# A change to a kernel

A Trainium2 kernel in raw Bass. Each change is traced through the code before it is run; then its result is given, and at the end why.

## The inputs

From the reference program:

~~~python
D_MODEL = 1024
BATCH = 1
SEQ = 1024
DEPTH = 2
DEC_BATCH = 8
DEC_SEQ = 4
PAST_LEN = 2048
PAGE_SIZE = 128
N_MIXERS = 2
N_MLA_LAYERS = (DEPTH + 1) // 2
N_RWKV_LAYERS = DEPTH // 2
N_META = 16
D_FF = 4 * D_MODEL
RMS_EPS = 1e-6
NEG_INF = -1e30
MLA_HEADS = 8
QK_NOPE = 128
QK_ROPE = 64
V_HEAD = 128
Q_LORA = 3 * D_MODEL // 8
KV_LORA = D_MODEL // 4
ROPE_THETA = 10000.0
ATTN_SCALE = (QK_NOPE + QK_ROPE) ** -0.5
Q_BLOCK = 128
RWKV_HEAD = 64
RWKV_HEADS = D_MODEL // RWKV_HEAD
DECAY_LORA = 64
AAA_LORA = 64
GATE_LORA = 128
GN_EPS = 64e-5
kernel_name = 'mla_rwkv7_hybrid_step'
~~~

The reference program's inputs, by name, type and shape:

~~~text
x_prompt: float32 [1, 1024, 1024]
x_sample: float32 [8, 4, 1024]
cache_kv_latent: float32 [1, 160, 128, 256]
cache_k_rope: float32 [1, 160, 128, 64]
state_wkv: float32 [1, 8, 16, 64, 64]
state_shift: float32 [1, 8, 1024]
page_table: int32 [8, 16]
meta_tokens: float32 [16, 1024]
norm_mix: float32 [2, 1024]
norm_ffn: float32 [2, 1024]
norm_final: float32 [1024]
mla_w_qkv_a: float32 [1, 1024, 704]
mla_q_a_norm: float32 [1, 384]
mla_kv_a_norm: float32 [1, 256]
mla_w_q_b: float32 [1, 384, 1536]
mla_w_kv_b: float32 [1, 256, 2048]
mla_w_o: float32 [1, 1024, 1024]
rwkv_mu: float32 [1, 6, 1024]
rwkv_w_r: float32 [1, 1024, 1024]
rwkv_w_k: float32 [1, 1024, 1024]
rwkv_w_v: float32 [1, 1024, 1024]
rwkv_w_o: float32 [1, 1024, 1024]
rwkv_decay_w0: float32 [1, 1024]
rwkv_decay_w1: float32 [1, 1024, 64]
rwkv_decay_w2: float32 [1, 64, 1024]
rwkv_a_w0: float32 [1, 1024]
rwkv_a_w1: float32 [1, 1024, 64]
rwkv_a_w2: float32 [1, 64, 1024]
rwkv_g_w1: float32 [1, 1024, 128]
rwkv_g_w2: float32 [1, 128, 1024]
rwkv_k_k: float32 [1, 1024]
rwkv_k_a: float32 [1, 1024]
rwkv_r_k: float32 [1, 16, 64]
rwkv_ln_w: float32 [1, 1024]
rwkv_ln_b: float32 [1, 1024]
ffn_w_up: float32 [2, 1024, 4096]
ffn_w_down: float32 [2, 4096, 1024]
~~~

## The kernel

This version passes the check below. Parts that the changes do not touch are left out, as marked.

~~~python
from contextlib import ExitStack
import concourse.bass as bass
from concourse import mybir
F32 = mybir.dt.float32
F32R = mybir.dt.float32r
I32 = mybir.dt.int32
ALU = mybir.AluOpType
ACT = mybir.ActivationFunctionType
AX = mybir.AxisListType.X
P = 128
D = 1024
KT = D // P
# ... lines 13 to 16 left out
T = NP + ND
# ... lines 18 to 33 left out
RH, RN = 16, 64
# ... lines 35 to 47 left out
    at, out = 0, {}
# ... lines 49 to 67 left out
    def add(self, ins, by=1):
# ... lines 69 to 75 left out
        self.eng, self.banks, self.filled, self.drained = eng, banks, Tally(filled), drained
# ... lines 77 to 83 left out
    def wait_drained(self, back=0):
        self.eng.wait_ge(self.drained, self.filled.value(back))
# ... lines 86 to 88 left out
    def wait(self, eng, chunk, n=None):
        eng.wait_ge(self.sem, chunk * self.per + (self.per if n is None else n))
class Drain:
    def __init__(self, eng, banks, filled, drained):
        self.eng, self.banks, self.filled, self.drained = eng, banks, filled, Tally(drained)
# ... lines 94 to 99 left out
    def do(self, ins, tally=None):
        self.last = self.order if tally is None else tally
        self.last.add(ins)
    def settle(self):
        self.eng.wait_ge(self.last.sem, self.last.value())
def program(nc, A, O):
    ctx = ExitStack()
    with ctx:
# ... lines 108 to 115 left out
        hT = sb("hT", [P, KT, T])
# ... lines 117 to 121 left out
        ARENA = BASE + NMIXTAB - NEARLY
# ... lines 123 to 145 left out
        arena = sb("arena", [P, ARENA])
# ... lines 147 to 161 left out
        def tab(name, rows=P):
# ... lines 163 to 214 left out
        wo = [Carve(past_at + at * NPG * (KVL + ROPE))(n, D) for at, n in ((2, 3), (0, 5))]
# ... lines 216 to 222 left out
        w_dn = [f(2, D) for _ in range(2)]
        relu = [f(384) for _ in range(4)]
        w_fin, fin = f(D), f(NT, 8)
# ... lines 226 to 237 left out
        shift_out = stage[1][0:9, KT * P:KT * P + D]
        zT = nT
        zx = Carve()
        w_lora = zx(D)
        AR = [zx(8, 2, P)]
        Bt, Kt, rate = [zx(8, P) for _ in range(3)]
# ... lines 244 to 251 left out
        wo2_23 = Carve(q.at)(2, D)
        AR.append(q(8, 2, P))
        wo2_456 = Carve(q.at)(3, D)
        P1, SA, XT = q(512), q(512), q(1024)
        DD, TT = q(512), q(512)
        prod = DD
        w_gate = q(D)
        assert q.at <= UP0 - KT * T
        lnw, lnb = q(D), q(D)
        S, Sm = q(8, P), q(8, P)
        vt = [q(D), std[:, 0:D]]
        Btok, Ktok = q(D), q(D)
# ... lines 264 to 270 stand in the diff
        assert q.at - xe_at >= D
        bonus_rows = q(P)
        assert q.at <= BASE
        mix_late = Carve(BASE)(NMIXTAB - NEARLY)
# ... lines 275 to 281 stand in the diff
        coef = [small[:, (5 + i) * 16:(6 + i) * 16] for i in range(2)]
        gc = small[:, 7 * 16:7 * 16 + P]
        ka1 = small[:, 7 * 16 + P:7 * 16 + P + 8]
        def heads(t, w, n=8):
            return t.rearrange("p (h w) -> p h w", h=n, w=w)
        def mixtab(rows, at, n):
            return mix_early[0:rows, at:at + n] if at < NEARLY else mix_late[0:rows, at - NEARLY:at - NEARLY + n]
        def mix(name, rows=P):
            at, n = MIXTAB[name]
            return mixtab(rows, at, n)
        P1_tail, SA_tail = [t.rearrange("p k t -> p (k t)") for t in (cum, kk)]
        def packed(t):
            return t.rearrange("p k t -> p (k t)").rearrange("p (k n) -> p k n", n=RN)
# ... lines 295 to 301 stand in the diff
        mixe_n, mixw_n = 4 * 16, 3 * 16
        out_n = 4 * 16
        yout = Carve()(NT, D)
# ... lines 305 to 307 left out
        v_filled, v_drained = sem("v_filled"), sem("v_drained")
# ... lines 309 to 334 left out
        coef_b, y_b, zt_b = Beat(sem("bonus_factors")), Beat(sem("outputs_ready")), Beat(sem("z_turned"))
# ... lines 336 to 341 left out
        ka_b, e32_b, x4_b, x5_b, xt_b, kf_b = [Beat(sem("key_factor_rest"))] + [Beat(sem(n), k) for n, k in (("blocks_of_32", 2), ("spread_16", 2), ("spread_32", 2), ("spread_turned", 2), ("key_factors", 1))]
# ... lines 343 to 352 left out
        v_d = nc.dram_tensor("v_scratch", (NT, P, D), F32).ap()
# ... lines 354 to 356 left out
        def meet(eng, here):
            here.add(eng.drain())
            here.n += 4
            eng.wait_ge(meet_s, here.n)
        def arrive(eng, here):
            here.add(eng.drain())
# ... lines 363 to 365 left out
        def _(pe):
# ... lines 367 to 371 left out
            def mm(out, lhsT, rhs, first, last, group=False):
                return pe.matmul(out, lhsT, rhs, start=first, stop=last, skip_group_check=group)
# ... lines 374 to 376 left out
            def turn(out, src, rows):
                return pe.transpose(out, src, ident[0:rows, 0:rows])
# ... lines 379 to 485 left out
            with pe.Fori(0, H // 2) as i:
# ... lines 487 to 498 left out
                for hh in range(2):
# ... lines 500 to 519 left out
                    if hh == 1:
                        wkv_t.add(pe.drain())
# ... lines 522 to 573 left out
            def score(b, n, piece, turned_at):
                ra.wait_drained(ra.filled.n - turned_at)
# ... lines 576 to 598 left out
            def values(n, turned_at):
                ra.wait_drained(ra.filled.n - turned_at)
# ... lines 601 to 607 left out
                pe.drain().then_inc(page_used, 1)
                return rv.filled.n
            def fold(n, values_at):
                rv.wait_drained(rv.filled.n - values_at)
# ... lines 612 to 615 left out
            for n in range(DB + 1):
# ... lines 617 to 631 left out
                if back:
                    values_at = values(n - 1, probs_at)
# ... lines 634 to 662 left out
            def feed(layer, between):
# ... lines 664 to 669 left out
                def pair(par, between=None):
                    lo_t.expect()
                    pe.wait_ge(hi_s, lo_t.value())
                    for n, (at, w) in enumerate(PIECES):
                        pe.wait_ge(nlo_s, split_at + n + 1)
                        for k in range(2):
                            cols = slice(k * P, (k + 1) * P)
# ... lines 677 to 682 left out
                    for n, (at, w) in enumerate(PIECES):
                        pe.wait_ge(u_s, u_t.value(4 - 2 * n))
                        for k in range(KT):
                            cols = slice(k * P, (k + 1) * P)
# ... lines 687 to 725 left out
            def through(tally):
                tally.add(pe.drain())
# ... lines 728 to 742 left out
            pe.drain().then_inc(lora_used, 1)
            mark["shift"] = ra.filled.n
            for half in range(2):
                b = ra.bank()
                for k in range(4):
                    ins = turn(b[0:9, k * P:(k + 1) * P], nT[:, 4 * half + k, NP - 1:T:DS], P)
# ... lines 749 to 766 left out
            def key_sums(c, w):
                sq_b.wait(pe, c)
                rv.done(sums_by_head(rv.bank(), w))
# ... lines 770 to 779 left out
            def big(m, token_major, between=None):
                for blk in range(4):
                    hi, lo = w_hi[blk % 2], w_lo[blk % 2]
                    pe.wait_ge(wlo_s, 4 * m + blk + 1)
                    for p, (at, w) in enumerate(PIECES):
# ... lines 785 to 799 left out
                        else:
                            for m_ in range(2):
                                cols = slice(m_ * P, (m_ + 1) * P)
                                b = ra.bank()
                                for k in range(KT):
                                    mm(b[:, 0:w], hi[:, k, cols], x_hi[:, k, at:at + w], k == 0, False)
                                    mm(b[:, 0:w], hi[:, k, cols], x_lo[:, k, at:at + w], False, False)
                                    ins = mm(b[:, 0:w], lo[:, k, cols], x_hi[:, k, at:at + w], False, k == KT - 1)
# ... lines 808 to 820 left out
            def first_chunk(blk, p):
# ... lines 822 to 825 left out
                if (blk, p) == (2, 0):
                    key_sums(0, P)
                if (blk, p) == (2, 2):
                    key_scales(0, P)
# ... lines 830 to 838 stand in the diff
                            ins = turn(b[0:w, k * P:(k + 1) * P], src[:, 4 * half + k, 0:w], P)
                        ra.done(ins)
            def bonus_sums(c, w):
                bonus_b.wait(pe, c)
                ra.done(sums_by_head(ra.bank(), w))
            def turn_bonus(w, summed_at):
                apart(a_drained, ra.filled.value(ra.filled.n - summed_at))
                b = ra.bank(free=ra.filled.n - summed_at <= 3)
                ra.done(turn(b[0:w, 0:P], bonus_rows[:, 0:w], P))
            def keep_busy(ring):
                b = ring.bank()
                mm(b[:, 0:2 * P], ident, table[:, 0:2 * P], True, True)
            def gates(c, w):
                gc_b.wait(pe, c)
                for at, n in GATES:
                    b = rv.bank()
                    rv.done(mm(b[0:w, 0:n], gc[:, 0:w], w_gate[:, at:at + n], True, True))
            def turn_z(c, w, out):
                z_b.wait(pe, c)
                for half in range(2):
                    b = ra.bank()
                    for k in range(4):
                        ct = 4 * half + k
                        ins = turn(b[:, k * w:(k + 1) * w], out[0:w, ct * P:(ct + 1) * P], w)
                    ra.done(ins)
            def on_halves(src, cts, right, n):
                pair = [rv.bank(ahead=1), rv.bank(free=True)][::-1]
                ends = []
                for j, ct in enumerate(cts):
                    for z in range(2):
                        rows = slice(z * RN, (z + 1) * RN)
                        ends.append(mm(pair[z][:, j * n:(j + 1) * n], src[rows, ct, :], right(rows, ct), True, True))
                for ins in ends[-2:]:
                    rv.done(ins)
            def before_keys(c, ar):
                b_b.wait(pe, c)
                for d in range(2):
                    on_halves(Bt, range(4 * d, 4 * d + 4), lambda rows, ct: ar[rows, ct, 0, :], P)
            def tail_halves(src, cts, right, n):
# ... lines 878 to 880 left out
                for j, ct in enumerate(cts):
                    for z in range(2):
                        rows = slice(z * RN, (z + 1) * RN)
                        ends.append(mm(pair[z][0:w, j * n * w:(j + 1) * n * w].rearrange("p (a w) -> p a w", a=n),
                                       src[rows, ct, 0:w], right(rows, ct), True, True))
                for ins in ends[-2:]:
                    rv.done(ins)
            def before_keys_tail(ar):
                b_b.wait(pe, 8)
                for d in range(2):
                    tail_halves(Bt, range(4 * d, 4 * d + 4), lambda rows, ct: ar[rows, ct, 0:1, 0:TAIL], 1)
            def b_with_r(d, ar):
                on_halves(Bt, range(4 * d, 4 * d + 4), lambda rows, ct: ar[rows, ct, 1, :], P)
            def k_with_both(d, n, ar):
                on_halves(Kt, range(4 * d + 2 * n, 4 * d + 2 * n + 2),
                          lambda rows, ct: ar[rows, ct, :, :].rearrange("p a w -> p (a w)"), 2 * P)
            def narrow(ring, drained):
                apart(ring.drained, ring.filled.value(min(ring.filled.n - drained, 3)))
# ... lines 899 to 958 stand in the diff
                def first_sums(d):
                    s_b.wait(pe, c)
                    b = ra.bank()
                    for k in range(4):
                        mm(b[:, k * P:(k + 1) * P], ar[:, 4 * d + k, 0, :], Sm[:, 4 * d + k, :], k == 0, False, True)
                    for j in range(8):
                        h = 8 * d + j
                        ins = mm(b[:, j * RN:(j + 1) * RN], NR[:, j * 2 * P:j * 2 * P + P],
                                 v[:, h * RN:(h + 1) * RN], False, j == 7, True)
                    ra.done(ins)
                def finals(d, taken, stated):
                    keep_busy(ra)
# ... lines 971 to 977 stand in the diff
                    taken()
                    ra.wait_drained(ra.filled.n - sa_at)
                    b = rv.bank()
                    for k in range(4):
                        ct = 4 * d + k
                        mm(b[:, k * P:(k + 1) * P], Btok[:, ct * P:(ct + 1) * P], SA[:, k * P:(k + 1) * P], True, False)
                        ins = mm(b[:, k * P:(k + 1) * P], Ktok[:, ct * P:(ct + 1) * P], v[:, ct * P:(ct + 1) * P], False, True)
                    rv.done(ins)
                    stated()
                    b = ra.bank()
                    for k in range(4):
                        mm(b[:, k * P:(k + 1) * P], ar[:, 4 * d + k, 1, :], Sm[:, 4 * d + k, :], k == 0, False, True)
                    for j in range(8):
                        h = 8 * d + j
                        mm(b[:, j * RN:(j + 1) * RN], RR[:, j * P:(j + 1) * P], SA[:, j * RN:(j + 1) * RN], False, False, True)
                        ins = mm(b[:, j * RN:(j + 1) * RN], NR[:, j * 2 * P + P:j * 2 * P + 2 * P], v[:, h * RN:(h + 1) * RN],
                                 False, j == 7, True)
                    ra.done(ins)
                def nothing():
# ... lines 997 to 1024 stand in the diff
            with pe.Fori(0, 3) as i:
                ra.filled.enter(i, 56)
# ... lines 1027 to 1031 left out
            chunk(7, 1, 3, wn=TAIL)
# ... lines 1033 to 1038 left out
            tail_halves(Bt, range(8), lambda rows, ct: ar[rows, ct, 1:2, 0:w], 1)
            bk_b.wait(pe, c)
            for d in range(2):
                tail_halves(Kt, range(4 * d, 4 * d + 4), lambda rows, ct: ar[rows, ct, :, 0:w], 2)
            mark["tail_masked"] = rv.filled.n
            bonus_sums(c, w)
            bonus_at = ra.filled.n
            turn_b_k(c, w)
            mark["tail_tokens"] = ra.filled.n
            turn_bonus(w, bonus_at)
            gates(7, P)
# ... lines 1050 to 1058 left out
            turned_at = ra.filled.n
            pe.wait_ge(s_done, 1)
            both = [ra.bank(ahead=1), ra.bank(free=True)][::-1]
            def seen_by(ct, n):
                cols = both[ct // 4][:, (ct % 4) * 2 * w:(ct % 4 + 1) * 2 * w]
                return cols.rearrange("p (a t) -> p a t", a=2)[:, :, seqs[n]]
# ... lines 1065 to 1076 left out
            turn_z(7, P, Y[1])
# ... lines 1078 to 1104 left out
            def change(n):
                b = rv.bank()
                for ct in range(8):
                    for z, rows in enumerate(halves_of):
                        cols = slice((2 * ct + z) * RN, (2 * ct + z + 1) * RN)
                        out = b[rows, ct * RN:(ct + 1) * RN]
                        if n == 0:
                            mm(out, Btok[0:NMETA, cols], SA_tail[0:NMETA, cols], True, False)
                            ins = mm(out, Ktok[0:NMETA, cols], v[0:NMETA, cols], False, True)
                        else:
                            at = 32 * ((n - 1) % 4)
                            ins = mm(out, keys_4[(n - 1) // 4][at:at + 2 * DS, cols], values_4[(n - 1) // 4][at:at + 2 * DS, cols],
# ... lines 1117 to 1166 left out
        def _(sp):
# ... lines 1168 to 1214 left out
            def gather(first, n):
                with sp.Fori(0, n) as j:
# ... lines 1217 to 1220 left out
                    for dst, src in ((at[:, 0:KVL], src_l), (at[:, KVL:], src_r)):
                        sp.dma_start(dst, src).then_inc(gather_s, 16)
# ... lines 1223 to 1340 left out
            def load_state(n):
                src = A["state_wkv"][0, n].rearrange("(c z) v k -> z v c k", z=2)
# ... lines 1343 to 1371 left out
            y_b.wait(sp, 8)
# ... lines 1373 to 1393 left out
        def _(pool):
# ... lines 1395 to 1419 left out
            def store_block(n):
                par, blk, t = n % 2, n % 4, stg_t[n % 2]
                pool.wait_ge(a_drained, mark["blocks"][n])
                if n >= 8:
                    src = stage[par].rearrange("p (t n) -> p t n", n=256)
                    cols = slice(blk * 256, (blk + 1) * 256)
# ... lines 1426 to 1429 left out
                for m_ in range(2):
                    src = stage[par][:, m_ * T:(m_ + 1) * T]
# ... lines 1432 to 1471 left out
            def chunk(c, par, finish=True, prepare=True, wn=P):
                if prepare:
                    scale_keys(c + 1, wn)
                if finish:
                    y_b.wait(pool, c - 1)
# ... lines 1477 to 1517 left out
            y_b.wait(pool, 7)
# ... lines 1519 to 1533 left out
            for t in range(NT):
                w = P if t < 8 else TAIL
                pool.wait_ge(fin_sq, 2 * t + 1)
                pool.tensor_scalar(fin[0:w, t, 2:3], fin[0:w, t, 0:1], 1.0 / D, EPS, ALU.mult, ALU.add).then_inc(fin_e, 1)
        @block.scalar
        def _(act):
# ... lines 1540 to 1543 left out
            def take(dst, rows, cols, view=None):
                b = ring.bank()[0:rows, 0:cols]
                lane.do(act.copy(dst, b if view is None else view(b)), ring.drained)
# ... lines 1547 to 1611 left out
            with act.Fori(0, H // 2) as i:
                ring.drained.enter(i, 2 * (8 + ATT_A))
                exp_t.enter(i, 2 * NQ)
                for hh in range(2):
# ... lines 1616 to 1625 left out
                    def turn(n_):
                        q = Q_ORDER[n_]
                        for j in range(0, q + 1, 4):
                            n = min(4, q + 1 - j)
                            take(pT[n_ % 2][0:QT, j * QT:(j + n) * QT], QT, n * QT)
# ... lines 1631 to 1639 left out
                ring.drained.leave(4, "act heads")
# ... lines 1641 to 1768 left out
            for at, w in PIECES:
                b = ring.bank()
                act.activation(lora[0:64, at:at + w], b[0:64, 0:w], ACT.Tanh)
                lane.do(act.copy(lora[64:P, at:at + w], b[64:P, 0:w]), ring.drained)
# ... lines 1773 to 1775 left out
            def signal(ins, beat):
                ins.then_inc(beat.sem, 1)
            def both_rates(c, w):
                for half in range(2):
                    for dst, row in ((sw, R_DW0), (rate, R_AW0)):
                        b = ring.bank()
                        for k in range(4):
                            ct = 4 * half + k
                            ins = act.activation(dst[:, ct, 0:w], b[:, k * w:(k + 1) * w], ACT.Sigmoid,
                                                 bias=prm[:, ct, row:row + 1])
                        lane.do(ins, ring.drained)
                        if half == 1:
                            signal(act.drain(), sw_b if dst is sw else rate_b)
            def lora_columns(c, w):
                signal(act.copy(lc[:, 0:w], lora[:, bass.ds(c * P, w)]), lc_b)
            def square_keys(c, w):
                kk_b.wait(act, c)
                signal(act.activation(kx[:, :, 0:w], kk[:, :, 0:w], ACT.Square), sq_b)
            def norms(c, w):
                clamp_b.wait(act, c)
                signal(act.activation(kn_sum[:, 0:w], kn_sum[:, 0:w], ACT.Sqrt), root_b)
            def decays(c, w, last=False):
# ... lines 1798 to 1801 left out
                signal(act.activation(pinv[:, :, 0:w], cum[:, :, 0:w], ACT.Exp, scale=W_SCALE), dec_b)
            def decays_before(c, w):
                cumx_b.wait(act, c)
                signal(act.activation(sw[:, :, 0:w], sw[:, :, 0:w], ACT.Exp, scale=-W_SCALE), decx_b)
            def diagonals(c, ma):
                m_b.wait(act, c)
                for i in range(4):
                    rows = slice(32 * i, 32 * i + 32)
                    act.copy(DD[rows, :].rearrange("p (h w) -> p h w", h=RH),
                             ma[rows, :].rearrange("p (h w) -> p h w", h=RH)[:, :, 32 * i:32 * i + 32])
                signal(act.drain(), diag_b)
            def diagonals_tail():
                m_b.wait(act, 8)
                act.copy(heads(DD, 32, RH)[0:32], heads(M_tail, TAIL, RH)[0:32, :, 0:32])
                act.copy(heads(DD, 32, RH)[32:TAIL, :, 0:16], heads(M_tail, TAIL, RH)[32:TAIL, :, 32:TAIL])
                signal(act.drain(), diag_b)
            def spread_tail():
                low_b.wait(act, 8)
                act.wait_ge(zero_s, 3)
# ... lines 1821 to 1828 stand in the diff
                take(bonus_rows[:, 0:w], P, w)
            def bonus_factors(par, w):
                take(coef[par][0:w, 0:RH].rearrange("p (j g z) -> p g j z", j=2, g=4), w, P,
                     lambda b: b.rearrange("p (g n) -> p g n", g=4)[:, :, 0:4].rearrange("p g (j z) -> p g j z", j=2))
                signal(act.drain(), coef_b)
            def quadrants(dst, w, src):
                for i in range(4):
                    rows = slice(32 * i, 32 * i + 32)
                    at = 32 * i % w
                    ins = act.copy(heads(dst, w)[rows, :, at:at + 32], heads(src, 32)[rows, :, :])
# ... lines 1839 to 1869 stand in the diff
                    ka_b.wait(act, 0)
                for ct in range(8):
                    ins = act.activation(kx[:, ct, 0:w], rate[:, ct, 0:w], ACT.Identity, bias=ka1[:, ct:ct + 1],
                                         scale=prm[:, ct, R_KA:R_KA + 1])
                signal(ins, kf_b)
            def squares(c, w, out):
                signal(act.copy(gc[:, 0:w], gate[:, bass.ds(c * P, w)]), gc_b)
                yc_b.wait(act, c)
                signal(act.activation(pinv[0:w].rearrange("p k t -> p (k t)"), out[0:w, :], ACT.Square), ysq_b)
            def deviations(c, w):
                var_b.wait(act, c)
                signal(act.activation(var[0:w, :], var[0:w, :], ACT.Sqrt, bias=eps[0:w, 1:2], scale=1.0 / RN), ystd_b)
            def take_z(dst, w):
                for half in range(2):
                    take(dst[:, 4 * half:4 * half + 4, :], P, 4 * w, lambda b: b.rearrange("p (k w) -> p k w", k=4))
            def z_to_store(c):
                if not isinstance(c, int) or c > 0:
                    z_out.wait(act, c - 1)
                take_z(zbuf, P)
                signal(act.drain(), zt_b)
# ... lines 1890 to 1943 stand in the diff
                    lora_columns(0, P)
                    both_rates(0, P)
# ... lines 1946 to 1980 left out
                        b = ring.bank()
                        lane.do(act.activation(gate[:, at:at + w], b[:, 0:w], ACT.Sigmoid), ring.drained)
# ... lines 1983 to 1988 stand in the diff
                for u in range(2):
                    chunk(i * 2 + (u + 1), 1 - u)
                ring.drained.leave(3, "act chunks")
            chunk(7, 1, wn=TAIL)
            bonus_out(TAIL)
            tokens(TAIL)
            bonus_factors(0, TAIL)
            squares(7, P, Y[1])
# ... lines 1997 to 2004 left out
            for dst in (P1_tail, SA_tail, Y[0]):
                for half in range(2):
                    take(dst[0:TAIL, half * 512:(half + 1) * 512], TAIL, 512)
            signal(act.drain(), y_b)
            def new_out(n):
                take(state_0 if n == 0 else states[n - 1], P, 512, lambda b: b.rearrange("p (k n) -> p k n", n=RN))
            squares(8, TAIL, Y[0])
# ... lines 2012 to 2026 left out
            def token_deviations(t):
# ... lines 2028 to 2030 left out
                act.activation(fin[0:w, t, 3:4], fin[0:w, t, 1:2], ACT.Sqrt, bias=fin[0:w, t, 2:3], scale=1.0 / D).then_inc(fin_std, 1)
# ... lines 2032 to 2038 left out
        def _(dve):
# ... lines 2040 to 2043 left out
            def take(dst, rows, cols, view=None):
                b = ring.bank()[0:rows, 0:cols]
                lane.do(dve.tensor_copy(dst, b if view is None else view(b)), ring.drained)
            def norm_piece(src, dst, n, row, seen, at, w):
# ... lines 2048 to 2051 left out
                for k in range(n):
                    ins = dve.scalar_tensor_tensor(out=dst[:, k, at:at + w], in0=src[:, k, at:at + w],
# ... lines 2054 to 2056 left out
            def norm(src, dst, n, row, at_mark):
                seen = Tally(a_drained, at_mark)
                for at, w in PIECES:
                    norm_piece(src, dst, n, row, seen, at, w)
# ... lines 2061 to 2099 left out
            with dve.Fori(0, H // 2) as i:
# ... lines 2101 to 2152 left out
                ring.drained.leave(4, "dve heads v")
# ... lines 2154 to 2197 left out
            def feed(layer):
# ... lines 2199 to 2236 left out
                u_t.add(dve.drain(), 4)
# ... lines 2238 to 2283 left out
            for half, row in ((0, 1), (1, 4)):
                cols = slice(64 * half, 64 * half + 64)
# ... lines 2286 to 2298 left out
            dve.drain().then_inc(dve_order, 1)
# ... lines 2300 to 2326 left out
            def signal(ins, beat):
                lane.do(ins, beat.tally)
# ... lines 2329 to 2334 left out
            def clamp(c, w):
                b = ring.bank()
                lane.do(dve.tensor_scalar(kn_sum[:, 0:w], b[:, 0:w], 1e-24, None, ALU.max), ring.drained)
                signal(dve.drain(), clamp_b)
            def sums(c, w, last=False):
                t = slice(0, w)
                sw_b.wait(dve, c)
                if last:
                    for k in range(8):
                        ins = dve.tensor_tensor_scan(cum[:, k, t], mix("tail_restart"), sw[:, k, t], 0.0, ALU.mult, ALU.add)
                    signal(ins, cum_b)
                    lane.settle()
                else:
# ... lines 2348 to 2351 left out
                    signal(dve.tensor_tensor(cum[:, :, t], cum[:, :, t], mid[:, 0:8].unsqueeze(2).broadcast_to([P, 8, w]),
                                             ALU.subtract), cum_b)
            def inverse_norms(c, w):
                root_b.wait(dve, c)
                signal(dve.reciprocal(kn_sum[:, 0:w], kn_sum[:, 0:w]), inv_b)
# ... lines 2357 to 2367 left out
            def b_keys(c, w):
# ... lines 2369 to 2374 left out
                signal(dve.tensor_tensor(Bt[:, :, t], kk[:, :, t], pinv[:, :, t], ALU.mult), b_b)
            def k_keys(c, w):
# ... lines 2377 to 2380 left out
                signal(dve.tensor_tensor(Kt[:, :, t], kx[:, :, t], pinv[:, :, t], ALU.mult), bk_b)
            def scale_state():
                lane.do(dve.tensor_copy(dend[:, 0:8].unsqueeze(2), pinc[:, :, P - 1:P]))
                signal(dve.tensor_tensor(Sm[:, :, :], S[:, :, :], dmid[:, 0:8].unsqueeze(2).broadcast_to([P, 8, P]),
                                         ALU.mult), s_b)
            def masked(dst, heads, table, n):
                for z in range(2):
                    b = ring.bank()
                    lane.do(dve.tensor_tensor(dst.rearrange("p (h z w) -> p h z w", h=heads, z=2)[:, :, z, :],
                                              b[:, 0:heads * n].rearrange("p (h w) -> p h w", h=heads),
                                              table.unsqueeze(1).broadcast_to([P, heads, n]), ALU.mult), ring.drained)
            def before_keys(c, ma):
                for d in range(2):
                    masked(ma[:, d * 1024:(d + 1) * 1024], 4, mix("below"), P)
                signal(dve.drain(), m_b)
            def masked_tail(dst, heads, table, n):
                for z in range(2):
                    b = ring.bank()
                    lane.do(dve.tensor_tensor(dst.rearrange("p (h z w) -> p h z w", h=heads, z=2)[:, :, z, :],
                                              b[0:TAIL, 0:heads * n].rearrange("p (h w) -> p h w", h=heads),
                                              table.unsqueeze(1).broadcast_to([TAIL, heads, n]), ALU.mult), ring.drained)
            def before_keys_tail():
                for d in range(2):
                    masked_tail(M_tail[:, d * 8 * TAIL:(d + 1) * 8 * TAIL], 4, mix("tail_below", TAIL), TAIL)
                signal(dve.drain(), m_b)
            def b_with_r():
                masked(RR, 4, mix("upto"), P)
            def k_with_both(n):
                at = MIXTAB["below"][0]
# ... lines 2410 to 2418 stand in the diff
                signal(dve.transpose(heads(XE32, 32), heads(XD32, 32)), e32_b)
            def low_inverses(c):
                odd = mix("odd_block")
                a = low_a.rearrange("p (r s) -> p r s", r=16)
                x = low_x.rearrange("p (r s) -> p r s", r=16)
                turned = TT.rearrange("p (r z s) -> p r z s", r=16, z=2)
# ... lines 2425 to 2431 left out
                lane.do(dve.tensor_scalar(low_a.rearrange("p (r s) -> p r s", r=16), turned[:, :, 0, :], odd[:, 0:1], None, ALU.mult))
                lane.settle()
                lane.do(dve.scalar_tensor_tensor(out=a, in0=turned[:, :, 1, :], scalar=odd[:, 1:2], in1=a, op0=ALU.mult, op1=ALU.add))
# ... lines 2435 to 2468 left out
                lane.do(dve.tensor_tensor(turned, x.unsqueeze(2).broadcast_to([P, 16, 2, 16]),
# ... lines 2470 to 2473 left out
                signal(dve.transpose(XE.rearrange("p (h z s) -> p s h z", h=RH, z=2),
# ... lines 2475 to 2479 left out
            def centre(c, w, out):
# ... lines 2481 to 2485 left out
                signal(dve.tensor_tensor(yh, yh, bc(mean, w), ALU.add), yc_b)
            def variances(c, w):
                ysq_b.wait(dve, c)
                signal(dve.tensor_reduce(var[0:w, 0:RH].unsqueeze(2), head_view(flat(pinv, P), w), AX, ALU.add), var_b)
            def scale_outputs(c, w, out):
                yh = head_view(out, w)
                ystd_b.wait(dve, c)
                lane.do(dve.reciprocal(var[0:w, :], var[0:w, :]))
                lane.settle()
                signal(dve.tensor_tensor(yh, yh, bc(var, w), ALU.mult), scaled_b)
            def gated(c, w, out):
# ... lines 2497 to 2501 left out
                signal(dve.drain(), z_b)
            def finish_all(c, w, out):
                centre(c, w, out)
                variances(c, w)
                scale_outputs(c, w, out)
                gated(c, w, out)
            def new_half(d):
                b = ring.bank()
                cts = slice(4 * d, 4 * d + 4)
                new = P1.rearrange("p (k w) -> p k w", k=4)
                lane.do(dve.tensor_tensor(new, b[:, :].rearrange("p (k w) -> p k w", k=4),
                                          halves.unsqueeze(1).broadcast_to([P, 4, P]), ALU.mult), ring.drained)
                lane.settle()
                tt(new, new, Sm[:, cts, :], ALU.add)
# ... lines 2516 to 2529 stand in the diff
                    clamp(c + 1, wn)
                if finish:
# ... lines 2532 to 2552 stand in the diff
                    before_keys(c + 1, MA[1 - par])
                if prepare:
                    k_keys(c + 1, wn)
                if finish:
                    gated(c - 1, P, Y[1 - par])
                if prepare:
# ... lines 2559 to 2561 left out
            beats = [cum_b, clamp_b, b_b, bk_b, s_b, yc_b, var_b, scaled_b, z_b, m_b, low_b, inv_b, e32_b]
# ... lines 2563 to 2566 left out
            signal(dve.drain(), ka_b)
# ... lines 2568 to 2574 left out
            k_keys(0, P)
            meet(dve, here)
            lane.do(dve.memset(low_x, 0.0))
# ... lines 2578 to 2584 stand in the diff
            low_inverses(0)
            chunk(0, 0, finish=False)
            with dve.Fori(0, 3) as i:
# ... lines 2588 to 2597 left out
            chunk(7, 1, wn=TAIL)
            dve.drain().then_inc(s_done, 1)
# ... lines 2600 to 2603 left out
            y_b.wait(dve, 7)
            finish_all(7, P, Y[1])
            y_b.wait(dve, 8)
            centre(8, TAIL, Y[0])
# ... lines 2608 to 2626 left out
            scale_outputs(8, TAIL, Y[0])
            for n in range(3, DB + 1):
                new_state(n)
            gated(8, TAIL, Y[0])
# ... lines 2631 to 2633 left out
            def tokens_out(t):
# ... lines 2635 to 2638 left out
                for half, (drained, banks) in enumerate(((a_drained, BA), (v_drained, BV))):
                    cols = slice(half * 512, (half + 1) * 512)
                    dve.scalar_tensor_tensor(out=yout[0:w, t, cols], in0=banks[(mark["tiles"][t][half] - 1) % 4][0:w, 0:512],
                                             scalar=fin[0:w, t, 4:5], in1=w_fin[0:w, cols], op0=ALU.mult, op1=ALU.mult).then_inc(drained, 1)
                dve.drain().then_inc(tile_out, 1)
# ... lines 2644 to 2654 left out
_OUTS = [("y_prompt", (1, SEQ, D)), ("y_sample", (DB, DS, D)), ("lat_p", (1, 1, NP, KVL)), ("rope_p", (1, 1, NP, ROPE)),
         ("lat_s", (1, DB, DS, KVL)), ("rope_s", (1, DB, DS, ROPE)), ("wkv_p", (1, 1, RH, RN, RN)),
         ("shift_p", (1, 1, D)), ("wkv_s", (1, DB, RH, RN, RN)), ("shift_s", (1, DB, D))]
# ... lines 2658 to 2662 left out
        at, n = TABLE[name] if name in TABLE else MIXTAB[name]
# ... lines 2664 to 2705 left out
    arrays, ins, outs = {}, {}, {}
# ... lines 2707 to 2711 left out
        ins[name] = nc.dram_tensor("in_" + name, a.shape, mybir.dt.from_np(a.dtype), kind="ExternalInput").ap()
# ... lines 2713 to 2717 left out
~~~

## The check

Each version is built for the chip and then run in the instruction-level simulator with its race detector on. The run must end, and the outputs must be finite and agree with the reference within bounds. A version can fail by a data race, a semaphore race, a deadlock, NaN or inf, wrong values, a read of memory that it has not written, or a refusal by the build. The simulator fills memory that was never written with NaN and refuses most reads of bytes that still belong to an earlier tile. The race detector takes semaphore waits and drains, with what follows from them, as order. Queue order serves between TensorE's matmuls and transposes, except in the row-tile case below; on another engine it does not order a compute instruction's write after an earlier compute instruction's read, whatever the distance. It also counts as data races, when nothing orders them, two engines on one PSUM bank and 32-partition quadrant, reads included; two matmuls from different row tiles of one tiling mode into one bank and quadrant; and two Pool instructions in which different Q7 cores both read or both write the same 16 partitions, the cores being counted from each operand's start partition. A wait on an engine's compute instruction covers its earlier compute instructions. Most reads of SBUF or PSUM bytes last written under another tensor's name are refused, padding included.

## Change 1, to the kernel above

~~~diff
--- before.py
+++ after.py
@@ -264,7 +264,8 @@
         Y = [q(D), q(D)]
         y = Y[0]
         zbuf = q(8, P)
-        X4, X5, W5 = q(512), q(1024), q(1024)
+        values_at = q.at
+        X4a, X5, W5, XT_b = q(512), q(512), q(512), q(1024)
         XD, XW6, XD32 = q(512), q(512), q(256)
         xe_at = q.at
         XE, XE32, low_a, low_x = q(512), q(256), q(256), q(256)
@@ -275,7 +276,8 @@
         hx = hT[:, :, :].rearrange("p k t -> p (k t)")
         MA = [hx[:, i * 2048:(i + 1) * 2048] for i in range(2)]
         RR, NR = hx[:, 4096:5120], hx[:, 5120:7168]
-        W4 = hx[:, 7168:8192]
+        W4, X4 = hx[:, 7168:7680], [X4a, hx[:, 7680:8192]]
+        XTs = [XT, XT_b]
         M_tail, XT_tail = MA[0][0:TAIL, 0:RH * TAIL], MA[0][0:TAIL, RH * TAIL:2 * RH * TAIL]
         FT = MA[1][:, 0:2 * 8 * TAIL].rearrange("p (k a t) -> p k a t", k=8, a=2)
         mean, var, mid, dmid, dend = [small[:, i * 16:(i + 1) * 16] for i in range(5)]
@@ -295,7 +297,7 @@
         states = [packed(t[:, 4 * i:4 * i + 4, :]) for t in (rc, kc, Sm, kx) for i in range(2)]
         state_0 = packed(cum[:, 0:4, :])
         keys_4 = [arena[:, xe_at:xe_at + D], Y[1]]
-        values_4 = [X5, W5]
+        values_4 = [arena[:, values_at:values_at + D], XT_b]
         wo2_01 = Carve(c.at)(2, D)
         wo2 = [wo2_01[:, 0], wo2_01[:, 1], wo2_23[:, 0], wo2_23[:, 1]] + [wo2_456[:, j] for j in range(3)] + [w_gate]
         assert 2 * D <= 2 * T
@@ -830,9 +832,9 @@
             big(2, True, first_chunk)
             meet(pe, here)
             mark["chunks_a"], mark["chunks_v"] = ra.filled.n, rv.filled.n
-            def turn_b_k(c, w):
+            def turn_b_k(c, w, sources=(Bt, Kt)):
                 bk_b.wait(pe, c)
-                for src in (Bt, Kt):
+                for src in sources:
                     for half in range(2):
                         b = ra.bank()
                         for k in range(4):
@@ -899,60 +901,55 @@
                 return ring.bank(free=True)
             def diagonal(h):
                 return [(slice(z * 64, (z + 1) * 64), slice(h * P + z * 64, h * P + (z + 1) * 64)) for z in range(2)]
-            def level_16(c, d, ma, filler):
+            drained_at = {}
+            def level_16_first(c, d, ma):
                 apart(x4_b.sem, c * x4_b.per + d + 1)
                 b = narrow(rv, rv.filled.n - 3)
                 for j in range(8):
                     for rows, cols in diagonal(8 * d + j):
-                        ins = mm(b[rows, j * 64:(j + 1) * 64], ma[rows, cols], X4[rows, j * 64:(j + 1) * 64], True, True)
+                        ins = mm(b[rows, j * 64:(j + 1) * 64], ma[rows, cols], X4[d][rows, j * 64:(j + 1) * 64], True, True)
                 rv.done(ins)
-                w4_at = rv.filled.n
-                filler()
-                if d == 1:
-                    keep_busy(rv)
-                b = narrow(rv, w4_at)
+                drained_at["w4", d] = rv.filled.n
+            def level_16_second(d):
+                b = narrow(rv, drained_at["w4", d])
                 for j in range(8):
                     h = 8 * d + j
                     for rows, _ in diagonal(h):
                         ins = mm(b[rows, j * 32:(j + 1) * 32], W4[rows, j * 64:(j + 1) * 64], XD[rows, h * 32:(h + 1) * 32], True, True)
                 rv.done(ins)
-            def level_32(c, d, ma, filler):
+            def level_32_first(c, d, ma):
                 apart(x5_b.sem, c * x5_b.per + d + 1)
                 b = narrow(ra, ra.filled.n - 3)
                 for j in range(8):
                     for rows, cols in diagonal(8 * d + j):
                         ins = mm(b[rows, j * 64:(j + 1) * 64], ma[rows, cols], X5[rows, j * 64:(j + 1) * 64], True, True)
                 ra.done(ins)
-                w5_at = ra.filled.n
-                filler()
+                drained_at["w5", d] = ra.filled.n
+            def level_32_second(c, d):
                 xt_b.wait(pe, c, d + 1)
-                keep_busy(ra)
-                b = narrow(ra, w5_at)
+                b = narrow(ra, drained_at["w5", d])
                 for j in range(8):
                     for rows, cols in diagonal(j):
-                        ins = mm(b[rows, j * 64:(j + 1) * 64], W5[rows, j * 64:(j + 1) * 64], XT[rows, cols], True, True)
+                        ins = mm(b[rows, j * 64:(j + 1) * 64], W5[rows, j * 64:(j + 1) * 64], XTs[d][rows, cols], True, True)
                 ra.done(ins)
-            def level_64(d, ma, fillers):
-                crossed_at = ra.filled.n
-                fillers[2]()
-                keep_busy(ra)
-                b = narrow(ra, crossed_at)
+                drained_at["x5", d] = ra.filled.n
+            def level_64_turned(d):
+                b = narrow(ra, drained_at["x5", d])
                 for j in range(8):
-                    ins = turn(b[0:64, j * 64:(j + 1) * 64], XT[0:64, j * P:j * P + 64], 64)
+                    ins = turn(b[0:64, j * 64:(j + 1) * 64], XTs[d][0:64, j * P:j * P + 64], 64)
                 ra.done(ins)
-                turned_at = ra.filled.n
-                fillers[0]()
-                keep_busy(ra)
-                b = narrow(ra, turned_at)
+                drained_at["turned", d] = ra.filled.n
+            def level_64_first(d, ma):
+                b = narrow(ra, drained_at["turned", d])
                 for j in range(8):
                     h = 8 * d + j
                     ins = mm(b[64:P, j * 64:(j + 1) * 64], ma[0:64, h * P + 64:(h + 1) * P], XW6[0:64, j * 64:(j + 1) * 64], True, True)
                 ra.done(ins)
-                w6_at = ra.filled.n
-                fillers[1]()
-                b = narrow(ra, w6_at)
+                drained_at["w6", d] = ra.filled.n
+            def level_64_second(d):
+                b = narrow(ra, drained_at["w6", d])
                 for j in range(8):
-                    ins = mm(b[0:64, j * 64:(j + 1) * 64], XW6[64:P, j * 64:(j + 1) * 64], XT[64:P, j * P + 64:(j + 1) * P], True, True)
+                    ins = mm(b[0:64, j * 64:(j + 1) * 64], XW6[64:P, j * 64:(j + 1) * 64], XTs[d][64:P, j * P + 64:(j + 1) * P], True, True)
                 ra.done(ins)
             def chunk(c, par, nth, finish=True, prepare=True, wn=P):
                 ar, v, ma = AR[par], vt[par], MA[par]
@@ -971,7 +968,7 @@
                     ra.wait_drained()
                     b = ra.bank()
                     for j in range(8):
-                        ins = mm(b[:, j * RN:(j + 1) * RN], XT[:, j * P:(j + 1) * P],
+                        ins = mm(b[:, j * RN:(j + 1) * RN], XTs[d][:, j * P:(j + 1) * P],
                                  P1[:, j * RN:(j + 1) * RN], True, True)
                     ra.done(ins)
                     sa_at = ra.filled.n
@@ -997,28 +994,47 @@
                     pass
                 def when(flag, f):
                     return f if flag else nothing
+                level_16_first(c, 0, ma)
                 r_b.wait(pe, c)
                 b_with_r(0, ar)
+                level_16_second(0)
+                level_16_first(c, 1, ma)
                 bk_b.wait(pe, c)
                 k_with_both(0, 0, ar)
                 k_with_both(0, 1, ar)
-                level_16(c, 0, ma, lambda: turn_b_k(c, P))
-                level_32(c, 0, ma, lambda: bonus_sums(c, P))
-                bonus_at = ra.filled.n - 1
+                level_16_second(1)
+                keep_busy(ra)
+                level_32_first(c, 0, ma)
+                turn_b_k(c, P, (Bt,))
+                level_32_second(c, 0)
+                bonus_sums(c, P)
+                bonus_at = ra.filled.n
+                level_32_first(c, 1, ma)
+                turn_b_k(c, P, (Kt,))
+                level_64_turned(0)
+                level_32_second(c, 1)
+                level_64_first(0, ma)
+                level_64_turned(1)
+                level_64_second(0)
+                level_64_first(1, ma)
                 v_in[par].wait(pe, nth)
-                level_64(0, ma, [when(prepare, lambda: key_sums(c + 1, wn)), lambda: first_sums(0), lambda: turn_bonus(P, bonus_at)])
+                first_sums(0)
+                if prepare:
+                    key_sums(c + 1, wn)
+                level_64_second(1)
+                turn_bonus(P, bonus_at)
                 finals(0, when(prepare, lambda: rates(c + 1, wn, 0)), when(prepare, lambda: (rates(c + 1, wn, 1), key_scales(c + 1, wn))))
                 b_with_r(1, ar)
                 k_with_both(1, 0, ar)
                 k_with_both(1, 1, ar)
-                level_16(c, 1, ma, nothing)
+                first_sums(1)
                 if wn == TAIL:
                     before_keys_tail(AR[1 - par])
                 elif prepare:
                     before_keys(c + 1, AR[1 - par])
-                level_32(c, 1, ma, when(finish, lambda: gates(c - 1, P)))
-                level_64(1, ma, [nothing, lambda: first_sums(1), nothing])
-                finals(1, when(finish, lambda: turn_z(c - 1, P, Y[1 - par])), nothing)
+                finals(1, when(finish, lambda: gates(c - 1, P)), nothing)
+                if finish:
+                    turn_z(c - 1, P, Y[1 - par])
             before_keys(0, AR[0])
             chunk(0, 0, 0, finish=False)
             pe.wait_ge(mixw_s, mixw_n)
@@ -1821,8 +1837,8 @@
                 act.copy(heads(XT_tail, TAIL, RH)[0:32, :, 0:32], heads(XD, 32, RH)[0:32])
                 act.copy(heads(XT_tail, TAIL, RH)[32:TAIL, :, 32:TAIL], heads(XD, 32, RH)[32:TAIL, :, 0:16])
                 act.drain().then_inc(xt_tail_s, 1)
-            def tokens(w):
-                for dst in (Btok, Ktok):
+            def tokens(w, dsts=(Btok, Ktok)):
+                for dst in dsts:
                     for half in range(2):
                         take(dst[0:w, half * 512:(half + 1) * 512], w, 512)
             def bonus_out(w):
@@ -1839,31 +1855,30 @@
                 return ins
             def spread_16(c, d):
                 low_b.wait(act, c)
-                if not isinstance(c, int) or c > 0 or d > 0:
-                    e32_b.wait(act, c, d)
-                signal(quadrants(X4, 64, XE[:, d * 256:(d + 1) * 256]), x4_b)
+                signal(quadrants(X4[d], 64, XE[:, d * 256:(d + 1) * 256]), x4_b)
             def spread_32(c, d):
                 e32_b.wait(act, c, d + 1)
-                signal(quadrants(X5[:, 0:512], 64, XE32), x5_b)
-                signal(quadrants(XT, P, XD32), xt_b)
+                signal(quadrants(X5, 64, XE32), x5_b)
+            def spread_turned(d):
+                signal(quadrants(XTs[d], P, XD32), xt_b)
             def take_w_32():
                 b = ring.bank()
                 for rows in (32, 96):
-                    ins = act.copy(heads(W5[:, 0:512], 64)[rows:rows + 32, :, 0:32], heads(b[:, :], 64)[rows:rows + 32, :, 0:32])
+                    ins = act.copy(heads(W5, 64)[rows:rows + 32, :, 0:32], heads(b[:, :], 64)[rows:rows + 32, :, 0:32])
                 lane.do(ins, ring.drained)
-            def take_x_32():
+            def take_x_32(d):
                 b = ring.bank()
                 for rows in (0, 64):
-                    ins = act.copy(heads(XT, P)[rows:rows + 32, :, rows + 32:rows + 64], heads(b[:, :], 64)[rows:rows + 32, :, 32:64])
+                    ins = act.copy(heads(XTs[d], P)[rows:rows + 32, :, rows + 32:rows + 64], heads(b[:, :], 64)[rows:rows + 32, :, 32:64])
                 lane.do(ins, ring.drained)
             def take_turned():
                 take(XW6[0:64, :], 64, 512)
             def take_w_64():
                 b = ring.bank()
                 lane.do(act.copy(XW6[64:P, :], b[64:P, :]), ring.drained)
-            def take_x_64():
+            def take_x_64(d):
                 b = ring.bank()
-                lane.do(act.copy(heads(XT, P)[0:64, :, 64:P], heads(b[:, :], 64)[0:64, :, :]), ring.drained)
+                lane.do(act.copy(heads(XTs[d], P)[0:64, :, 64:P], heads(b[:, :], 64)[0:64, :, :]), ring.drained)
             def key_factors(c, w):
                 clamp_b.wait(act, c)
                 if isinstance(c, int) and c == 0:
@@ -1890,54 +1905,56 @@
             def chunk(c, par, finish=True, prepare=True, wn=P):
                 if prepare:
                     lora_columns(c + 1, wn)
-                tokens(P)
                 spread_32(c, 0)
+                spread_turned(0)
                 take_w_32()
+                tokens(P, (Btok,))
+                spread_32(c, 1)
+                take_x_32(0)
                 bonus_out(P)
+                spread_turned(1)
+                take_w_32()
+                tokens(P, (Ktok,))
+                take_turned()
+                take_x_32(1)
+                take_w_64()
+                take_turned()
+                take_x_64(0)
+                take_w_64()
                 if prepare:
                     square_keys(c + 1, wn)
-                take_x_32()
-                bonus_factors(par, P)
+                take(P1, P, 512)
+                take_x_64(1)
                 if finish:
                     squares(c - 1, P, Y[1 - par])
-                take_turned()
-                take_w_64()
+                bonus_factors(par, P)
+                take(SA, P, 512)
                 if prepare:
                     norms(c + 1, wn)
+                    both_rates(c + 1, wn)
                 if finish:
                     deviations(c - 1, P)
-                take(P1, P, 512)
-                take_x_64()
-                take(SA, P, 512)
-                if prepare:
-                    both_rates(c + 1, wn)
-                spread_16(c, 1)
                 if prepare:
                     decays(c + 1, wn, wn == TAIL)
                 take(Y[par][:, 0:512], P, 512)
                 if prepare:
                     decays_before(c + 1, wn)
                     key_factors(c + 1, wn)
-                spread_32(c, 1)
-                take_w_32()
+                take(P1, P, 512)
+                take(SA, P, 512)
                 if wn == TAIL:
                     diagonals_tail()
                 elif prepare:
                     diagonals(c + 1, MA[1 - par])
-                take_x_32()
-                take_turned()
-                take_w_64()
-                take(P1, P, 512)
-                take_x_64()
-                take(SA, P, 512)
+                take(Y[par][:, 512:1024], P, 512)
+                signal(act.drain(), y_b)
                 if finish:
                     z_to_store(c - 1)
-                take(Y[par][:, 512:1024], P, 512)
-                signal(act.drain(), y_b)
                 if wn == TAIL:
                     spread_tail()
                 elif prepare:
                     spread_16(c + 1, 0)
+                    spread_16(c + 1, 1)
             def first_chunk(n, p):
                 if (n, p) == (8, 2):
                     act.wait_ge(xm_s, 9)
@@ -1983,6 +2000,7 @@
             meet(act, here)
             diagonals(0, MA[0])
             spread_16(0, 0)
+            spread_16(0, 1)
             chunk(0, 0, finish=False)
             with act.Fori(0, 3) as i:
                 ring.drained.enter(i, 56)
@@ -2410,9 +2428,11 @@
                 masked(NR[:, n * 1024:(n + 1) * 1024], 2, mixtab(P, at, 2 * P), 2 * P)
             def level_16(d):
                 b = ring.bank()
-                lane.do(dve.tensor_tensor(heads(W4[:, 0:512], 64), heads(b[:, :], 64),
+                lane.do(dve.tensor_tensor(heads(W4, 64), heads(b[:, :], 64),
                                           mix("siblings_16").unsqueeze(1).broadcast_to([P, 8, 64]), ALU.mult), ring.drained)
             def blocks_32(c, d):
+                if d == 1:
+                    xt_b.wait(dve, c, 1)
                 b = ring.bank()
                 lane.do(dve.tensor_tensor(XD32, XD[:, d * 256:(d + 1) * 256], b[:, 0:256], ALU.add), ring.drained)
                 lane.settle()
@@ -2516,14 +2536,16 @@
                 lane.settle()
                 tt(S[:, cts, :], new, dend[:, 4 * d:4 * d + 4].unsqueeze(2).broadcast_to([P, 4, P]), ALU.mult)
             def chunk(c, par, finish=True, prepare=True, wn=P):
-                b_with_r()
-                k_with_both(0)
-                k_with_both(1)
                 if finish:
                     y_b.wait(dve, c - 1)
                 level_16(0)
+                b_with_r()
+                blocks_32(c, 0)
+                level_16(1)
+                k_with_both(0)
+                k_with_both(1)
+                blocks_32(c, 1)
                 scale_state()
-                blocks_32(c, 0)
                 if finish:
                     centre(c - 1, P, Y[1 - par])
                 if prepare:
@@ -2532,21 +2554,18 @@
                     variances(c - 1, P)
                 if prepare:
                     inverse_norms(c + 1, wn)
-                if finish:
-                    scale_outputs(c - 1, P, Y[1 - par])
                 new_half(0)
                 if prepare:
                     normed_keys(c + 1, wn)
                     sums(c + 1, wn, wn == TAIL)
+                if finish:
+                    scale_outputs(c - 1, P, Y[1 - par])
                 b_with_r()
                 k_with_both(0)
                 k_with_both(1)
                 if prepare:
                     a_keys(c + 1, 1 - par, wn)
-                level_16(1)
-                if prepare:
                     b_keys(c + 1, wn)
-                blocks_32(c, 1)
                 if wn == TAIL:
                     before_keys_tail()
                 elif prepare:
@@ -2578,7 +2597,7 @@
             lane.settle()
             lane.do(dve.memset(low_x[:, 0:256:17], 1.0))
             lane.settle()
-            for t in (X4, X5[:, 0:512], W5[:, 0:512], XT):
+            for t in (*X4, X5, W5, *XTs):
                 lane.do(dve.memset(t, 0.0))
             dve.wait_ge(zero_s, 2)
             before_keys(0, MA[0])
~~~

### Trace

1. Hunks in order.
   - Carve: X4 becomes X4a and `hx[:, 7680:8192]`; X5 and W5 shrink to 512; XT_b (1024) is new.
   - `values_4` now names X4a plus X5, and XT_b.
   - `turn_b_k` takes its sources as an argument.
   - PE: the `level_*` functions are split, with `drained_at` holding the counts, and XTs[d] replaces XT.
   - PE `chunk`: both inverse halves run first, then `first_sums(0)`, `finals(0)`, the second R/K products, `first_sums(1)`, `before_keys`, `finals(1)`.
   - Act: `tokens` is split, `spread_16` loses its `e32_b` wait, `spread_turned` is new, and the takes are reordered.
   - DVE: `blocks_32` gains an `xt_b` wait for d = 1, and `chunk` is reordered.
   - DVE memset list: two X4 and two XT.

2. Space. Old: 512+1024+1024 = 2560. New: 512+512+512+1024 = 2560. X4[1] ends at column 8192 of hx, inside the part W4 used to cover. The arena offsets after the carve do not move.

3. Does the ra ring match act's takes? PE fills are:
   - W5(0) 1, Bt 2-3, x32(0) 4, bonus 5, W5(1) 6, Kt 7-8
   - turned(0) 9, x32(1) 10, w64(0) 11, turned(1) 12, x64(0) 13, w64(1) 14
   - P1 15, x64(1) 16, turned bonus 17, SA 18, rates 19-22, Y 23
   - P1 24, SA 25, Y 26, z 27-28

   Act takes them in that same order. Two chunks make 56, which `ring.drained.enter(i, 56)` agrees with.

4. Do the `narrow` waits cover each copied operand?
   - `level_32_second(0)`: W5 is fill 1 and the count is 3, so back 2 waits for 1.
   - `level_32_second(1)`: W5 is fill 6 and the count is 9, so back 3 waits for 6.
   - `level_64_turned(0)`: x32(0) is fill 4 and the count is 8, so back is capped at 3 and waits for 5.
   - `level_64_first(0)` waits for 9, `level_64_turned(1)` for 10, (0)'s second for 11, `level_64_first(1)` for 12, (1)'s second for 14.

   All are sufficient.

5. XW6 is shared by both halves. Act's second `take_turned` needs fill 12, issued after `level_64_first(0)` read rows 0:64. The second `take_w_64` needs fill 14, issued after `level_64_second(0)` read rows 64:128. A wait on a PE instruction covers its earlier ones, so both overwrites are ordered.

6. X4, X5, XE32 and XD32. `spread_16(c + 1, d)` overwrites X4[d] long after fills that follow `level_16_first(c, d)`, so the deleted `e32_b` wait is not needed for it. `spread_32(c, 1)` follows `take_w_32`, whose fill follows the PE read of X5. DVE's second `blocks_32` has `xt_b.wait(dve, c, 1)`; act signals that after reading XE32 and XD32 for half 0. The next chunk's `y_b.wait(dve, c - 1)` covers `spread_turned(1)`.

7. The rv order. PE: W4(0) 1, b_with_r 2-3, XD product 4, W4(1) 5, k 6-9, XD product 10. DVE: `level_16(0)`, `b_with_r`, `blocks_32(c, 0)`, `level_16(1)`, two `k_with_both`, `blocks_32(c, 1)`. They agree. `level_16_second(0)` waits back 2 to fill 1, and (1) waits back 3 from 9 to 6, past fill 5. W4 is overwritten for d = 1 after DVE has waited on fill 4, so the PE read of W4(0) is closed.

8. Is there a cycle in the second half? PE's `before_keys(c + 1)` needs `b_b`. DVE reaches `b_keys` after the second masks and act's decays. Act does those after the first Y take and before its second P1. Every fill needed up to there comes earlier on PE. No cycle appears in the printed lines.

9. Who orders the read of NR and RR for d = 0? DVE writes them through `masked(RR, ...)` and `masked(NR[:, n * 1024:(n + 1) * 1024], ...)`. PE reads NR in `first_sums(0)` after `s_b.wait(pe, c)`. DVE issues `scale_state()` after both masks and `blocks_32(c, 1)`, so the increment of `s_b` covers those writes. Ordered.

10. The same question for d = 1. PE now runs `b_with_r(1, ar)`, `k_with_both(1, 0, ar)`, `k_with_both(1, 1, ar)`, `first_sums(1)`. Call the rv fills f1-f2 for R, f3-f4 for NR columns 0:1024 and f5-f6 for columns 1024:2048. DVE writes NR while draining f3-f6. In `first_sums(1)` the matmuls read `NR[:, j * 2 * P:j * 2 * P + P]` for j = 0..7, which is both halves of NR.

11. Which waits stand between? `first_sums` has `s_b.wait(pe, c)`, and `scale_state` signals `s_b` once per chunk, before these masks; `first_sums(0)` has already passed the same value. `ra.bank()` waits on act's `a_drained`. For fill 24 of a four-bank ring that is an early act copy. Act in that stretch does both rates, decays and the Y take, none of which waits for DVE's second `k_with_both`. The rv waits inside the last `on_halves` come before f5 and f6 are even written, so they cannot imply that DVE drained f5 and f6.

12. Did something close this before? The removed `level_16(c, 1, ma, nothing)` stood there. Its `narrow(rv, w4_at)` waited for DVE's copy of W4, made after `b_with_r` and both `k_with_both` on DVE. `first_sums(1)` came after that. Its replacements `level_16_first/second` for d = 1 now run before `finals(0)`. `before_keys`, with its `b_b` wait, stands after `first_sums(1)`, which is too late for this read.

13. Can another path order it? PE's in-order queue orders only PE. The PE matmul read of NR and the DVE mask write of columns 1024:2048 lie in SBUF on two engines. DVE's write waits for fill f5 or f6 only, which is earlier than the read. So neither is ordered before the other. On the chip the matmul could take half 0's NR. Chunk 0 already meets this, since its code is unconditional.

14. Remaining: `values_4[1]` is now XT_b, read late, in `finals(1)` of chunk 7. The lines that fill it are left out, so nothing is concluded there. The RR read in `finals(1)` follows `ra.wait_drained` and `before_keys`; `b_b` from `b_keys`, after the masks on DVE, orders it for prepared chunks.

15. Weighing: step 11's read is unordered on every schedule and is met in chunk 0, before any tail code. Rings, scratch reuse and space hold as far as printed. The forecast is that the race detector reports a data race on NR in hT, between DVE's `k_with_both` mask writes and PE's `first_sums(1)`.

Verdict before the run: it fails with a data race (chance of passing: 4 in 100).

### Result

The version failed with a data race.

~~~text
RaceCondition: Single-core race (core 0)
READ(hT) without proper synchronization with prior op WRITE(hT) which is DVE instruction #1767, but this READ is only synchronized with DVE instructions through #1766.
Prior Instruction I-16463 : DVE TensorTensor wait:S[v_filled]>=766 out=[dt.float32@hT_set+5120:[[8576, 128], [512, 2], [1, 256]]] in=[dt.float32@bank5_set:[[512, 128], [1, 512]], dt.float32@arena_set+41700:[[42166, 128], [0, 2], [1, 256]]] op=AluOpType.mult  update:S[v_drained]++1
Current Instruction I-7020 :  PE Matmult out=[dt.float32@bank3_set:[[512, 128], [1, 64]]] in=[dt.float32@arena_set+30048:[[42166, 128], [1, 64]], dt.float32@hT_set+5120:[[8576, 128], [1, 128]]] start_tensor_calc=False stop_tensor_calc=False tile_size=(128, 128) tile_position=(0, 0) 
~~~

## Trying a fix

Steps 10 to 12 found this: I-16463, DVE #1767, is the first NR mask at `hT_set+5120` (z = 0 of `k_with_both(0)`), and I-7020 is `first_sums(1)` reading those bytes, ordered only through #1766. A repair must make PE wait for every second-half mask.

~~~diff
--- before.py
+++ after.py
@@ -1028,4 +1028,5 @@
                 k_with_both(1, 0, ar)
                 k_with_both(1, 1, ar)
+                rv.wait_drained()
                 first_sums(1)
                 if wn == TAIL:
~~~

`rv.wait_drained()` waits for the drain of the last mask, so all of NR and RR is written before `first_sums(1)` and `finals(1)`. No fill or byte total changes. DVE reaches those masks on work that PE issued by `finals(0)` and on Act work before fill 24, so no cycle appears. The remaining risk is a hidden second fault in the reordered scratch or in the tail's reuse of X4a, X5 and XT_b, partly in left-out lines. Chance of passing: 77 in 100.

The patched version passed the check.

The pass confirms that `rv.wait_drained()` closes the race and deadlocks nothing, and it showed no second fault; the patched version was not run on a chip. The wait cures the fault. It gives up an overlap: the four `Sm` matmuls that open `first_sums(1)` read no `NR` and now wait too. The moved halves stay. `finals(1)`, which reads `RR` and `NR` again, is covered by the same wait.

## Why change 1 failed

The deciding rule is the check's: a read on one engine needs a path of waits or drains from the write on another. The Trainium skill's architecture page likewise calls unsynchronised access by independent engines a real hazard.

The last `on_halves` takes the banks that f1 and f2 used in a four-bank ring, so PE is ordered after the two `RR` masks and no later one. Before the change, the `narrow(rv, w4_at)` inside `level_16(c, 1, ma, nothing)` supplied the rest. A chip could multiply with the first half's `NR`; not run.

The trace in hindsight. The forecast was right. Steps 11 and 12 decided it.

Three details are false, and none touches the verdict. Step 8 puts act's decays after the first Y take, but `decays(c + 1, wn, wn == TAIL)` stands before `take(Y[par][:, 0:512], P, 512)`; only `decays_before` and `key_factors` follow it. Step 1 has both inverse halves run before `first_sums(0)`, but `level_64_second(1)` comes after it. Step 11 calls the drain that fill 24 waits for an early act copy; by step 3's count it is that of fill 20, one of the Sigmoid activations in `both_rates`, which also does not wait for these masks. Steps 11 and 13 are narrower than the fault. They follow f5 and f6, while the message names the f3 write, in columns 0:1024 of `NR`; f3 and f4 were open too.

Recounted and sound: 28 ra fills per chunk of the loop and 56 for two, 10 rv fills in the first part, and the `narrow` waits of steps 4 and 7.

Step 14 left `values_4` open on omitted lines. The patched version passed the check, so the simulator found no fault there.

To carry over. When a step is moved away from between a producer's fills and a later reader of the drained result, list the waits it carried. Then work out how far the remaining ring waits reach: in a four-bank ring, taking banks for the last two fills proves only that the fills four earlier were drained.
